# A change to a kernel

A Trainium2 kernel in Tile. Each change is traced through the code before it is run; then its result is given, and at the end why.

## The inputs

From the reference program:

~~~python
D_MODEL = 1024
BATCH = 1
SEQ = 128
DEPTH = 1
DEC_BATCH = 1
DEC_SEQ = 512
PAST_LEN = 128
GRID_W = 64
MLA_HEADS = 8
QK_NOPE = 128
QK_ROPE = 64
V_HEAD = 128
Q_LORA = 256
KV_LORA = 256
ROPE_BASE = 10000.0
ATTN_BLOCK = 128
SSD_HEADS = 16
SSD_HEADDIM = 64
SSD_INNER = SSD_HEADS * SSD_HEADDIM
SSD_GROUPS = 4
SSD_STATE = 64
SSD_CONV = 3
SSD_CHUNK = 128
SSD_CONV_DIM = SSD_INNER + 2 * SSD_GROUPS * SSD_STATE
D_FF = 2816
FFN_CONV = 3
EPS = 1e-6
IN_SPLITS = (Q_LORA, KV_LORA, QK_ROPE, SSD_INNER, SSD_INNER, SSD_GROUPS * SSD_STATE,
             SSD_GROUPS * SSD_STATE, 2 * SSD_HEADS, D_MODEL, D_MODEL)
IN_COLS = Q_LORA + KV_LORA + QK_ROPE + 2 * SSD_INNER + 2 * SSD_GROUPS * SSD_STATE + 2 * SSD_HEADS + 2 * D_MODEL
kernel_name = "hybrid_mla_ssd_convffn_diffusion_step"
~~~

The reference program's inputs, by name, type and shape:

~~~text
x_prompt: float32 [1, 128, 1024]
x_sample: float32 [1, 512, 1024]
c: float32 [1, 1024]
cache_ckv: float32 [1, 1, 128, 256]
cache_krope: float32 [1, 1, 128, 64]
state_ssd: float32 [1, 1, 2, 16, 64, 64]
c_ctx: float32 [1024]
w_ada: float32 [1, 1024, 6144]
b_ada: float32 [1, 6144]
norm_attn_g: float32 [1, 1024]
w_in: float32 [1, 1024, 5216]
q_norm_g: float32 [1, 256]
kv_norm_g: float32 [1, 256]
w_uq: float32 [1, 256, 1536]
w_ukv: float32 [1, 256, 2048]
w_o_mla: float32 [1, 1024, 1024]
ssd_conv_w: float32 [1, 3, 1536]
ssd_conv_b: float32 [1, 1536]
ssd_dt_bias: float32 [1, 2, 16]
ssd_A_log: float32 [1, 2, 16]
ssd_D: float32 [1, 16]
ssd_norm_g: float32 [1, 1024]
w_o_ssd: float32 [1, 1024, 1024]
w_out: float32 [1, 1024, 1024]
norm_ffn_g: float32 [1, 1024]
w_up: float32 [1, 1024, 5632]
ffn_conv_w: float32 [1, 3, 5632]
ffn_conv_b: float32 [1, 5632]
w_down: float32 [1, 2816, 1024]
final_norm_g: float32 [1024]
~~~

## The kernel

This version passes the check below.

~~~python
import math
from contextlib import ExitStack
import numpy as np
import concourse.bass as bass
import concourse.tile as tile
from concourse import mybir
from concourse._compat import with_exitstack
F32 = mybir.dt.float32
F32R = mybir.dt.float32r
AF = mybir.ActivationFunctionType
ALU = mybir.AluOpType
AX = mybir.AxisListType
D = 1024
NP = 128
NS = 512
T = NP + NS
CTX = 128
KD = D // 128
H = 8
HP = H // 2
SH = 16
NG = 4
NC = T // 128
DFF = 2816
NF = DFF // 128
HALF = 384
GRID_W = 64
EPS = 1e-6
RAW = 4
WARM = 40
WARM2 = 8
ROWS = 8
NR1 = 4
SCALE = 1.0 / math.sqrt(192)
L0 = 512 - HALF
V_GATT, V_GFFN, V_GFIN, V_BADA = 0, 8, 16, 24
V_GQ, V_GKV, V_GSSD, V_DSSD = 72, 74, 76, 84
V_CW, V_CB = 92, 128
V_FW, V_FB = 140, 272
V_DTB, V_ALOG, V_EPS, V_END = 316, 348, 380, 381
@with_exitstack
def trunk_kernel(ctx: ExitStack, tc: tile.TileContext, a: dict):
    nc = tc.nc
    PE, ACT, DVE, POOL = nc.tensor, nc.scalar, nc.vector, nc.gpsimd
    cp = ctx.enter_context(tc.tile_pool(name="cp", bufs=1))
    ws = ctx.enter_context(tc.tile_pool(name="ws", bufs=2))
    pg = ctx.enter_context(tc.tile_pool(name="pg", bufs=21))
    pp = ctx.enter_context(tc.tile_pool(name="pp", bufs=2, space=bass.MemoryType.PSUM))
    uid = [0]
    def nm(s):
        uid[0] += 1
        return f"{s}{uid[0]}"
    def page(dt=F32, pool=None):
        return (pool or pg).tile([128, T], dt, tag="pgr", name=nm("pg"))
    def stage():
        return pg.tile([128, T], F32, tag="stg", name=nm("st"), bufs=2)
    def big():
        return pp.tile([128, 1024], F32, tag="big", name=nm("big"), bufs=2)
    def small():
        return pp.tile([128, 512], F32, tag="sm", name=nm("sm"), bufs=4)
    def f(x):
        return x.bitcast(F32)
    def sub(eng, out, x, hi):
        eng.tensor_tensor(out, x, f(hi), ALU.subtract)
    def split(hi, lo, src, eng=None):
        ACT.copy(hi, src)
        sub(eng or DVE, lo, src, hi)
    wn = [0]
    def wpair(pool=None, bufs=2):
        p = pool or ws
        return (
            p.tile([128, 1024], F32R, tag="whi", name=nm("whi"), bufs=bufs),
            p.tile([128, 1024], F32R, tag="wlo", name=nm("wlo"), bufs=bufs),
        )
    def wload(src, n, eng=None, pair=None):
        raw = ws.tile([128, 1024], F32, tag="raw", name=nm("raw"), bufs=RAW)
        nc.sync.dma_start(raw[:, :n], src)
        hi, lo = pair or wpair()
        split(hi[:, :n], lo[:, :n], raw[:, :n], eng or POOL)
        return hi, lo
    def mm3(outs, hi, lo, rhs, first, last):
        plan = [(hi, rhs[0]), (hi, rhs[1]), (lo, rhs[0])]
        for i, (w, r) in enumerate(plan):
            for o, s in outs:
                PE.matmul(o, w, r[:, s], start=first and i == 0, stop=last and i == 2)
    def halves(ps):
        return [(ps[:, L0:512], slice(0, HALF)), (ps[:, 512 : 512 + T - HALF], slice(HALF, T))]
    def mid(ps):
        return ps[:, L0 : L0 + T]
    GROUPS = ((0, slice(0, NP)), (1, slice(NP, T)))
    cv = cp.tile([128, KD, 2], F32)
    nc.scalar.dma_start(cv, a["cvec"])
    vec = cp.tile([128, V_END], F32)
    cons = cp.tile([128, 6 * 128], F32)
    ident, ones, le, ge, gt, lt = (cons[:, i * 128 : (i + 1) * 128] for i in range(6))
    gtr = cp.tile([128, 128], F32R)
    ltr = cp.tile([128, 128], F32R)
    eps = vec[:, V_EPS : V_EPS + 1]
    mod = cp.tile([128, 48, 2], F32)
    a1 = cp.tile([128, 8, 2], F32)
    a2 = cp.tile([128, 8, 2], F32)
    def sumsq(sqs, c):
        ps = small()
        for i in range((c.stop - c.start) // 128):
            o = c.start + i * 128
            for n, sq in enumerate(sqs):
                PE.matmul(ps[:, i : i + 1], sq[:, o : o + 128], ones[:, 0:1], start=n == 0, stop=n == len(sqs) - 1)
        return ps
    def rstd_cols(ps, n, nt):
        st = ws.tile([128, 8], F32, tag="rst", name=nm("rst"), bufs=2)[:, 0:nt]
        ACT.activation(st, ps[:, 0:nt], AF.Sqrt, bias=eps, scale=1.0 / n)
        DVE.reciprocal(st, st)
        return st
    def diag(dg, st):
        for i in range(st.shape[1]):
            DVE.tensor_scalar(dg[:, i * 128 : (i + 1) * 128], ident, st[:, i : i + 1], None, ALU.mult)
    def rstd_rows(ps, n, c):
        w = c.stop - c.start
        dg = ws.tile([128, HALF], F32, tag="dg", name=nm("dg"), bufs=1)[:, 0:w]
        diag(dg, rstd_cols(ps, n, w // 128))
        rp = small()[:, 0:w]
        PE.matmul(rp, ones, dg, start=True, stop=True)
        return rp
    dummy = cp.tile([128, 1], F32)
    def sqrt_table(x):
        ACT.activation(dummy, x[:, 0:1], AF.Sqrt)
    PARTS = (slice(0, HALF), slice(HALF, T))
    def rstd_full(sq, n, out, dg):
        st = rstd_cols(sumsq([sq], slice(0, T)), n, NC)
        diag(dg, st)
        for c in PARTS:
            rp = small()[:, 0 : c.stop - c.start]
            PE.matmul(rp, ones, dg[:, c], start=True, stop=True)
            ACT.copy(out[:, c], rp)
    def add_sq(acc, x, sq):
        ACT.activation(sq, x, AF.Square)
        if acc is not None:
            POOL.tensor_tensor(sq, sq, acc, ALU.add)
        return sq
    def ada_mm(js, raws=None):
        n = len(js)
        ps = small()
        for i, j in enumerate(js):
            raw = raws[i] if raws else ws.tile([128, 1024], F32, tag="raw", name=nm("raw"), bufs=RAW)
            nc.sync.dma_start(raw, a["w_ada"][j])
            for s in range(2):
                for g in range(4):
                    k = 2 * g + s
                    PE.matmul(
                        ps[32 * g : 32 * g + 32, i * 128 : (i + 1) * 128],
                        cs[:, k, :],
                        raw[:, k * 128 : (k + 1) * 128],
                        start=s == 0,
                        stop=s == 1,
                        tile_position=(0, 32 * g),
                    )
        sb = raw[:, 0 : n * 128]
        ACT.copy(sb, ps[:, 0 : n * 128])
        return ps, sb
    def ada_sum(js, ps, sb):
        n = len(js)
        pt = ps[:, 256 : 256 + n * 128]
        for i in range(n):
            c = slice(i * 128, (i + 1) * 128)
            PE.transpose(pt[:, c], sb[:, c], ident)
        st = ws.tile([128, 2, 2], F32, tag="adast", name=nm("adast"), bufs=2)
        DVE.tensor_reduce(st[:, 0:n, :], pt.rearrange("p (i g r) -> p i r g", g=4, r=32)[:, :, 0:2, :], AX.X, ALU.add)
        for i, j in enumerate(js):
            DVE.tensor_scalar(mod[:, j, :], st[:, i, :], vec[:, V_BADA + j : V_BADA + j + 1], None, ALU.add)
    def ada_rows(tiles, tile, nraw):
        crow = []
        for r in range(2):
            t = tile("crow", 2)
            nc.sync.dma_start(t, a["crow"][r : r + 1, :].to_broadcast([128, D]))
            ACT.activation(t, t, AF.Silu)
            crow.append(t)
        left = list(tiles)
        def step(after):
            j = left.pop(0)
            raw = tile("araw", nraw)
            nc.sync.dma_start(raw, a["w_adar"][j - 16])
            with tc.issue_after(after.ins):
                for r in range(2):
                    out = raw if r else tile("junk", 1)
                    DVE.scalar_tensor_tensor(out, raw, 1.0, crow[r], ALU.mult, ALU.mult, accum_out=mod[:, j, r : r + 1])
                DVE.tensor_scalar(mod[:, j, :], mod[:, j, :], vec[:, V_BADA + j : V_BADA + j + 1], None, ALU.add)
        return step
    def scale_col(out, sc, g):
        DVE.tensor_scalar(out, sc, 1.0, vec[:, g : g + 1], ALU.add, ALU.mult)
    def modulate(xn, acol, sh, hi, lo, eng):
        for r, s in GROUPS:
            DVE.tensor_scalar(xn[:, s], xn[:, s], acol[:, r : r + 1], sh[:, r : r + 1], ALU.mult, ALU.add)
        ACT.copy(hi, xn)
        sub(eng, lo, xn, hi)
    xn = []
    sqp = ctx.enter_context(ExitStack())
    tmp = sqp.enter_context(tc.tile_pool(name="tmp", bufs=3))
    warm = tmp.tile([128, 512], F32R, name="warm", bufs=1)
    wps = small()
    def warm_up(n):
        for _ in range(n):
            PE.matmul(wps, warm[:, 0:128], warm, start=True, stop=True)
    def ada_h(k):
        js = (8 + k, k)
        parts[k] = (js, *ada_mm(js, [tmp.tile([128, 1024], F32, tag="araw", name=nm("araw"), bufs=8) for _ in range(2)]))
    def ada_col(k):
        if k < ROWS:
            ada_sum(*parts.pop(k))
        scale_col(a1[:, k, :], mod[:, 8 + k, :], V_GATT + k)
    def make_h(k):
        (POOL if k in (3, 5) else DVE).tensor_tensor(xn[k], xn[k], r, ALU.mult)
        hi, lo = page(F32R), page(F32R)
        modulate(xn[k], a1[:, k, :], mod[:, k, :], hi, lo, POOL if k in (1, 3, 5) else DVE)
        hT.append((hi, lo))
    def first_raw(src, n):
        raw = ws.tile([128, 1024], F32, tag="raw", name=nm("raw"), bufs=RAW)[:, 0:n]
        nc.sync.dma_start(raw, src)
        return [t[:, 0:n] for t in wpair(tmp, 3)] + [raw]
    def first_split(w):
        split(w[0], w[1], w[2], POOL)
    parts = {}
    hT = []
    kv = [page(), page()]
    krdt = cp.tile([128, T], F32)
    cs = cp.tile([128, KD, 32], F32)
    r = tmp.tile([128, T], F32, tag="r", name="r0", bufs=2)
    dg = tmp.tile([128, T], F32, tag="r", name="dg0", bufs=2)
    with tc.manual_schedule(engines={PE.engine, ACT.engine, DVE.engine, nc.sync.engine}):
        DVE.memset(f(warm), 0.0)
        DVE.memset(cs, 0.0)
        ACT.activation(cs[:, :, 0:2], cv, AF.Silu)
        sqrt_table(cs[:, 0, 2:])
        warm_up(WARM)
        for k in range(KD):
            t = page()
            nc.sync.dma_start(t, a["xT"][k])
            xn.append(t)
        nc.sync.dma_start(vec, a["vecs"])
        nc.sync.dma_start(cons, a["consts"])
        sqs = []
        for k in range(KD):
            sq = tmp.tile([128, T], F32, tag="sq", name=nm("sq"), bufs=5)
            ACT.activation(sq, xn[k], AF.Square)
            sqs.append(sq)
            if k == 3:
                POOL.tensor_tensor(sq, sq, sqs[2], ALU.add)
            elif k != 2 and k:
                DVE.tensor_tensor(sqs[0], sqs[0], sq, ALU.add)
            if k == 6:
                DVE.tensor_tensor(sqs[0], sqs[0], sqs[3], ALU.add)
        st = rstd_cols(sumsq([sqs[0]], slice(0, T)), D, NC)
        diag(dg, st)
        ada_h(0)
        first = [first_raw(a["w_ckv"][0], 1024)]
        first_split(first[0])
        first.append(first_raw(a["w_ckv"][1], 1024))
        first.append(first_raw(a["w_krdt"], 768))
        for c in PARTS:
            rp = small()[:, 0 : c.stop - c.start]
            PE.matmul(rp, ones, dg[:, c], start=True, stop=True)
            ACT.copy(r[:, c], rp)
        first_split(first[1])
        ada_col(0)
        make_h(0)
        first_split(first[2])
        outs3 = [halves(big()), halves(big()), [(small()[:, 0:HALF], slice(0, HALF)), (small()[:, 0 : T - HALF], slice(HALF, T))]]
        ada_h(1)
        warm_up(WARM2)
        ada_col(1)
        make_h(1)
        for k in range(KD):
            if k + 2 < ROWS:
                ada_h(k + 2)
            for (hi, lo, _), outs in zip(first, outs3):
                m = hi.shape[1] // KD
                s = slice(k * m, (k + 1) * m)
                mm3([(o[:m], c) for o, c in outs], hi[:, s], lo[:, s], hT[k], k == 0, k == KD - 1)
            if k + 2 < KD:
                ada_col(k + 2)
                make_h(k + 2)
    for dst, outs in zip(kv + [krdt[:96]], outs3):
        for o, c in outs:
            ACT.copy(dst[:, c], o[: dst.shape[0]])
    ACT.copy(gtr, gt)
    ACT.copy(ltr, lt)
    sqp.close()
    def proj(src, n=128, m=128):
        hi, lo = wload(src, KD * m)
        ps = big()
        for k in range(KD):
            s = slice(k * m, (k + 1) * m)
            outs = [(o[:m], c) for o, c in halves(ps)]
            mm3(outs, hi[:, s], lo[:, s], hT[k], k == 0, k == KD - 1)
        return ps
    scr = {}
    def spill(name, m, st):
        d = tc.dram_tile([128, T], F32, name=f"scr_{name}{m}")
        nc.sync.dma_start(d, st)
        scr[name, m] = d
    def gate_tile(name, m):
        ps = proj(a["w_" + name][m])
        st = stage()
        ACT.copy(st, mid(ps))
        spill(name, m, st)
    def conv(dst, p, w, b):
        ACT.activation(dst, p, AF.Identity, bias=vec[:, b : b + 1], scale=vec[:, w + 1 : w + 2])
        for lo_, hi_ in ((0, NP), (NP, T)):
            DVE.scalar_tensor_tensor(
                dst[:, lo_ + 1 : hi_], p[:, lo_ : hi_ - 1], vec[:, w : w + 1], dst[:, lo_ + 1 : hi_], ALU.mult, ALU.add
            )
            DVE.scalar_tensor_tensor(
                dst[:, lo_ : hi_ - 1], p[:, lo_ + 1 : hi_], vec[:, w + 2 : w + 3], dst[:, lo_ : hi_ - 1], ALU.mult, ALU.add
            )
    def xbc_tile(m):
        ps = proj(a["w_xbc"][m])
        t = stage()
        conv(t, mid(ps), V_CW + 3 * m, V_CB + m)
        spill("xbc", m, t)
    tiles = [lambda m=m: xbc_tile(m) for m in range(12)]
    tiles += [lambda m=m: gate_tile("gm", m) for m in range(8)]
    per_head = [[] for _ in range(H)]
    for n, fn in enumerate(tiles):
        per_head[n * H // len(tiles)].append(fn)
    att = ExitStack()
    ost = ExitStack()
    op = ost.enter_context(tc.tile_pool(name="op", bufs=8, side="right"))
    awk = ExitStack()
    ap = awk.enter_context(tc.tile_pool(name="ap", bufs=1))
    cos = ap.tile([128, NS], F32)
    nc.scalar.dma_start(cos, a["rope"][0])
    sin = ap.tile([128, NS], F32)
    nc.scalar.dma_start(sin, a["rope"][1])
    swap = [(i + 16) % 32 for i in range(32)]
    def rope(x, pool, n=128):
        sw = pool.tile([128, NS], F32, tag="sw", name=nm("sw"))
        xs = x[:n, NP:T]
        DVE.stream_shuffle(sw[:n], xs, swap)
        POOL.tensor_tensor(sw[:n], sw[:n], sin[:n], ALU.mult)
        DVE.tensor_tensor(xs, xs, cos[:n], ALU.mult)
        DVE.tensor_tensor(xs, xs, sw[:n], ALU.add)
    def normed(srcs, gcol, n):
        sqs = []
        for i, t in enumerate(srcs):
            sq = ap.tile([128, T], F32, tag="sq", name=nm("sq"), bufs=2)
            ACT.activation(sq, t, AF.Square)
            sqs.append(sq)
        for c in PARTS:
            rp = rstd_rows(sumsq(sqs, c), n, c)
            for i, t in enumerate(srcs):
                DVE.scalar_tensor_tensor(t[:, c], t[:, c], vec[:, gcol + i : gcol + i + 1], rp, ALU.mult, ALU.mult)
    cq = []
    for i in range(2):
        ps = proj(a["w_cq"][i])
        t = page()
        ACT.copy(t, mid(ps))
        cq.append(t)
    normed(kv, V_GKV, 256)
    KT = T + CTX
    ckv = []
    for i in range(2):
        nc.scalar.dma_start(a["out_ckv"][i], kv[i][:, 0:NP])
        hi = ap.tile([128, KT], F32R, name=nm("ckvh"))
        lo = ap.tile([128, KT], F32R, name=nm("ckvl"))
        split(hi[:, 0:T], lo[:, 0:T], kv[i])
        c = ap.tile([128, CTX], F32, tag="cctx", name=nm("cctx"))
        nc.scalar.dma_start(c, a["cckvT"][i])
        split(hi[:, T:KT], lo[:, T:KT], c)
        ckv.append((hi, lo))
    normed(cq, V_GQ, 256)
    cqs = []
    for i in range(2):
        hi = ap.tile([128, T], F32R, name=nm("cqh"))
        lo = ap.tile([128, T], F32R, name=nm("cql"))
        split(hi, lo, cq[i])
        cqs.append((hi, lo))
    nc.scalar.dma_start(a["out_kr"], krdt[0:64, 0:NP])
    kr = page()
    DVE.tensor_copy(kr[0:64], krdt[0:64])
    rope(kr, ap, 64)
    nc.scalar.dma_start(kr[64:128], kr[0:64])
    krc = ap.tile([128, CTX], F32, tag="cctx", name="krc")
    nc.scalar.dma_start(krc, a["ckrT"])
    krs = (ap.tile([128, KT], F32R, name="krh"), ap.tile([128, KT], F32R, name="krl"))
    split(krs[0][:, 0:T], krs[1][:, 0:T], kr)
    split(krs[0][:, T:KT], krs[1][:, T:KT], krc)
    oT = []
    def attend(q, qr, k, v, hh, qs, ks, out, ntile):
        nk = (ks.stop - ks.start) // 128
        probs = []
        rr = slice(64 * hh, 64 * hh + 64)
        for t in range(ntile):
            qc = slice(qs + 128 * t, qs + 128 * t + 128)
            w = min(nk * 128, 320)
            parts = []
            for n0 in range(0, nk * 128, w):
                ps = small()
                parts.append((ps[:, 0:w], slice(ks.start + n0, ks.start + n0 + w)))
            mm3(parts, q[0][:, qc], q[1][:, qc], k, True, False)
            for w_, k_, rows in ((qr, krs[0], slice(0, 128)), (qr, krs[1], rr)):
                for sv, sl in parts:
                    PE.matmul(sv, w_[rows, qc], k_[rows, sl], start=False, stop=k_ is krs[1])
            st = ap.tile([128, 8], F32, tag="st", name=nm("st"), bufs=6)
            n = len(parts)
            for i, (sv, _) in enumerate(parts):
                DVE.reduce_max(st[:, i : i + 1], sv, AX.X)
            DVE.tensor_scalar(st[:, 2:3], st[:, 0:1], st[:, n - 1 : n], -SCALE, ALU.max, ALU.mult)
            p = ap.tile([128, 640], F32, tag="p", name=nm("p"), bufs=4)
            pv = p[:, 0 : nk * 128]
            for i, (sv, _) in enumerate(parts):
                ACT.activation(
                    p[:, i * w : (i + 1) * w], sv, AF.Exp, bias=st[:, 2:3], scale=SCALE, accum_out=st[:, 4 + i : 5 + i]
                )
            if n == 2:
                DVE.tensor_tensor(st[:, 4:5], st[:, 4:5], st[:, 5:6], ALU.add)
            DVE.reciprocal(st[:, 3:4], st[:, 4:5])
            DVE.tensor_scalar(pv, pv, st[:, 3:4], None, ALU.mult)
            probs.append(p)
        n = 128 * ntile
        po = small()
        for kt in range(nk):
            pt = small()
            for t in range(ntile):
                PE.transpose(pt[:, t * 128 : (t + 1) * 128], probs[t][:, kt * 128 : (kt + 1) * 128], ident)
            ph = ap.tile([128, 512], F32R, tag="pth", name=nm("pth"), bufs=2)
            pl = ap.tile([128, 512], F32R, tag="ptl", name=nm("ptl"), bufs=2)
            split(ph[:, :n], pl[:, :n], pt[:, :n])
            vt = ks.start // 128 + kt
            vc = slice(128 * hh, 128 * hh + 128)
            mm3([(po[:, :n], slice(0, n))], v[0][:, vt, vc], v[1][:, vt, vc], (ph, pl), kt == 0, kt == nk - 1)
        ACT.copy(out, po[:, :n])
    def lowrank(wh, wl, off, src, n, evac):
        w = n // 2
        parts = [(small()[:, 0:w], slice(j * w, j * w + w)) for j in range(2)]
        for i in range(2):
            s = slice(off + 128 * i, off + 128 * i + 128)
            mm3(parts, wh[:, s], wl[:, s], src[i], i == 0, i == 1)
        for p, c in parts:
            evac(p, c)
    for fn in per_head[0]:
        fn()
    per_head[0] = []
    for hp in range(HP):
        uh, ul = wload(a["w_rv"][hp], 768, DVE)
        qrt = ap.tile([128, T], F32, tag="sq", name=nm("qrt"), bufs=2)
        lowrank(uh, ul, 0, cqs, T, lambda p, c: ACT.copy(qrt[:, c], p))
        rope(qrt, ap)
        qrd = ap.tile([128, T], F32, tag="sq", name=nm("qrd"), bufs=2)
        nc.sync.dma_start(qrd[64:128], qrt[0:64])
        nc.sync.dma_start(qrd[0:64], qrt[64:128])
        qrs = []
        for hh in range(2):
            qr = ap.tile([128, T], F32R, tag=f"qr{hh}", name=nm("qr"))
            own, dup = slice(64 * hh, 64 * hh + 64), slice(64 - 64 * hh, 128 - 64 * hh)
            ACT.copy(qr[own], qrt[own])
            ACT.copy(qr[dup], qrd[dup])
            sub(POOL, qr[dup], qrd[dup], qr[dup])
            qrs.append(qr)
        v = (
            ap.tile([128, 6, 256], F32R, tag="vh", name=nm("vh")),
            ap.tile([128, 6, 256], F32R, tag="vl", name=nm("vl")),
        )
        for t2 in range(3):
            ps = small()
            for j in range(2):
                tc_ = slice((2 * t2 + j) * 128, (2 * t2 + j + 1) * 128)
                for i in range(2):
                    s = slice(256 + 256 * i, 512 + 256 * i)
                    mm3([(ps[:, j * 256 : (j + 1) * 256], s)], ckv[i][0][:, tc_], ckv[i][1][:, tc_], (uh, ul), i == 0, i == 1)
            pv = ps.rearrange("p (j n) -> p j n", j=2)
            split(v[0][:, 2 * t2 : 2 * t2 + 2, :], v[1][:, 2 * t2 : 2 * t2 + 2, :], pv)
        for hh in range(2):
            h = 2 * hp + hh
            uh, ul = wload(a["w_qk"][h], 512, DVE)
            q = (ap.tile([128, T], F32R, tag="qh", name=nm("qh")), ap.tile([128, T], F32R, tag="ql", name=nm("ql")))
            lowrank(uh, ul, 0, cqs, T, lambda p, c: split(q[0][:, c], q[1][:, c], p))
            k = (ap.tile([128, KT], F32R, tag="kh", name=nm("kh")), ap.tile([128, KT], F32R, tag="kl", name=nm("kl")))
            lowrank(uh, ul, 256, ckv, KT, lambda p, c: split(k[0][:, c], k[1][:, c], p))
            o = page(F32, op)
            oT.append(o)
            attend(q, qrs[hh], k, v, hh, 0, slice(0, NP), o[:, 0:NP], 1)
            attend(q, qrs[hh], k, v, hh, NP, slice(NP, KT), o[:, NP:T], 4)
            for fn in per_head[h]:
                fn()
    awk.close()
    swk = ExitStack()
    sd = swk.enter_context(tc.tile_pool(name="sd", bufs=1))
    op2 = att.enter_context(tc.tile_pool(name="op2", bufs=16))
    for h in range(H):
        o = (page(F32R, op2), page(F32R, op2))
        split(o[0], o[1], oT[h])
        oT[h] = o
    ost.close()
    xst = ExitStack()
    xp = xst.enter_context(tc.tile_pool(name="xp", bufs=8, side="right"))
    ps = small()
    for c in range(NC):
        PE.transpose(ps[:, c * 96 : (c + 1) * 96], krdt[:96, c * 128 : (c + 1) * 128], ident[:96, :96])
    dtr = ps[:, 0 : NC * 96].rearrange("p (c n) -> p c n", c=NC)[:, :, 64:96]
    S3 = [128, NC, 32]
    dt = sd.tile(S3, F32)
    e1 = sd.tile(S3, F32)
    e2 = sd.tile(S3, F32)
    e3 = sd.tile(S3, F32)
    DVE.tensor_tensor(dt, dtr, vec[:, V_DTB : V_DTB + 32].unsqueeze(1).to_broadcast(S3), ALU.add)
    ACT.activation(e1, dt, AF.Abs)
    ACT.activation(e1, e1, AF.Exp, scale=-1.0)
    DVE.tensor_scalar(e2, e1, 2.0, None, ALU.add)
    DVE.reciprocal(e2, e2)
    DVE.tensor_tensor(e1, e1, e2, ALU.mult)
    DVE.tensor_tensor(e2, e1, e1, ALU.mult)
    DVE.tensor_scalar(e3, e2, 1.0 / 17, None, ALU.mult)
    for n in (15, 13, 11, 9, 7, 5, 3):
        DVE.scalar_tensor_tensor(e3, e3, 1.0 / n, e2, ALU.add, ALU.mult)
    DVE.scalar_tensor_tensor(e3, e3, 1.0, e1, ALU.add, ALU.mult)
    DVE.tensor_scalar(dt, dt, 0.0, None, ALU.max)
    DVE.scalar_tensor_tensor(dt, e3, 2.0, dt, ALU.mult, ALU.add)
    ea = sd.tile([128, 32], F32)
    ACT.activation(ea, vec[:, V_ALOG : V_ALOG + 32], AF.Exp)
    dA = sd.tile(S3, F32)
    DVE.scalar_tensor_tensor(dA, dt, -1.0, ea.unsqueeze(1).to_broadcast(S3), ALU.mult, ALU.mult)
    dAh = sd.tile(S3, F32R)
    dAl = sd.tile(S3, F32R)
    split(dAh, dAl, dA)
    ps = small()
    PE.matmul(ps[:, 0:80], le, dA[:, :, 0:16], start=True, stop=True)
    PE.matmul(ps[:, 80:160], ge, dA[:, :, 16:32], start=True, stop=True)
    PE.matmul(ps[:, 160:320], ones, dA.rearrange("p c n -> p (c n)"), start=True, stop=True)
    ac = sd.tile(S3, F32)
    for d in range(2):
        DVE.tensor_copy(ac[:, :, 16 * d : 16 * d + 16], ps[:, 80 * d : 80 * d + 80].rearrange("p (c n) -> p c n", c=NC))
    tot = ps[:, 160:320].rearrange("p (c n) -> p c n", c=NC)
    cdec = sd.tile(S3, F32)
    ACT.activation(cdec, tot, AF.Exp)
    wd = sd.tile(S3, F32)
    DVE.tensor_tensor(wd, tot, ac, ALU.subtract)
    ACT.activation(wd, wd, AF.Exp)
    DVE.tensor_tensor(wd, wd, dt, ALU.mult)
    ACT.activation(ac, ac, AF.Exp)
    eh = sd.tile([128, NC, 64], F32R)
    split(eh[:, :, 0:32], eh[:, :, 32:64], ac)
    ps = small()
    for c in range(4):
        PE.transpose(ps[:64, c * 128 : (c + 1) * 128], f(eh)[:, c + 1, :], ident)
    eT = sd.tile([64, NS], F32R)
    ACT.copy(eT, ps[:64, :])
    self_ = sd.tile([64, SH * 128], F32R, name="sel")
    for q4 in range(4):
        st = page()[:64, 0:512]
        nc.scalar.dma_start(st, a["sel"][:, q4 * 512 : (q4 + 1) * 512])
        DVE.tensor_copy(self_[:, q4 * 512 : (q4 + 1) * 512], st)
    mg = []
    ar = att.enter_context(tc.tile_pool(name="ar", bufs=1))
    ada_next = ada_rows((*range(16, 24), *range(40, 48)), lambda tag, bufs: ar.tile([128, D], F32, tag=tag, name=nm(tag), bufs=bufs), NR1)
    for m in range(8):
        g = page()
        nc.sync.dma_start(g, scr["gm", m])
        ACT.activation(g, g, AF.Sigmoid)
        hi, lo = wload(a["w_o_mla"][m], 1024)
        ps = big()
        for k in range(8):
            s = slice(k * 128, (k + 1) * 128)
            mm3(halves(ps), hi[:, s], lo[:, s], oT[k], k == 0, k == 7)
        t = page()
        ev = DVE.tensor_tensor(t, mid(ps), g, ALU.mult)
        d = tc.dram_tile([128, T], F32, name=f"scr_mg{m}")
        nc.sync.dma_start(d, t)
        mg.append(d)
        for _ in range(2):
            ada_next(ev)
    att.close()
    ssd = ExitStack()
    sp = swk.enter_context(tc.tile_pool(name="sp", bufs=1))
    def k2(dt=F32):
        return sp.tile([128, 512], dt, tag="k2", name=nm("k2"), bufs=9)
    xb = []
    for m in range(12):
        t = page(F32, xp) if m < 8 else sp.tile([128, T], F32, tag="bc", name=nm("bc"), bufs=4)
        nc.sync.dma_start(t, scr["xbc", m])
        ACT.activation(t, t, AF.Silu)
        xb.append(t)
    xtok = [sp.tile([128, D], F32, name=f"xtok{c}") for c in range(NC)]
    btok = [sp.tile([128, 256], F32, name=f"btok{c}") for c in range(NC)]
    for c in range(NC):
        cc = slice(c * 128, (c + 1) * 128)
        ps = small()
        for j in range(2):
            PE.transpose(ps[:, j * 128 : (j + 1) * 128], xb[8 + j][:, cc], ident)
        ACT.copy(btok[c], ps[:, 0:256])
        for m4 in range(2):
            ps = small()
            for j in range(4):
                PE.transpose(ps[:, j * 128 : (j + 1) * 128], xb[4 * m4 + j][:, cc], ident)
            ACT.copy(xtok[c][:, 512 * m4 : 512 * m4 + 512], ps)
    hf = [sp.tile([128, D], F32, name=f"hf{c}") for c in range(4)]
    nc.scalar.dma_start(hf[0][0:64], a["h0T"][0:64])
    nc.scalar.dma_start(hf[3][64:128], a["h0T"][64:128])
    for c in range(NC):
        for g in range(NG):
            if g % 2 == 0:
                ps = small()
            xw = k2().rearrange("p (d n) -> p d n", d=2)
            for d, eng in enumerate((DVE, POOL)):
                w = wd[:, c, 16 * d + 4 * g : 16 * d + 4 * g + 4].unsqueeze(2).to_broadcast([128, 4, 64])
                eng.tensor_tensor(
                    xw[:, d, :].rearrange("p (h n) -> p h n", h=4),
                    xtok[c][:, 256 * g : 256 * g + 256].rearrange("p (h n) -> p h n", h=4),
                    w,
                    ALU.mult,
                )
            for d in range(2):
                PE.matmul(
                    ps[64 * d : 64 * d + 64, 256 * (g % 2) : 256 * (g % 2) + 256],
                    btok[c][:, 64 * g : 64 * g + 64],
                    xw[:, d, :],
                    start=True,
                    stop=True,
                    tile_position=(0, 64 * d),
                )
            if g % 2 == 0:
                continue
            qc = slice(512 * (g // 2), 512 * (g // 2) + 512)
            if c == 0:
                st = k2()
                ACT.copy(st, ps)
                nc.sync.dma_start(a["out_ssd"][:, qc], st)
            if 0 < c < 4:
                ACT.copy(hf[c][0:64, qc], ps[0:64])
            if c > 1:
                ACT.copy(hf[c - 2][64:128, qc], ps[64:128])
    for s in range(3):
        for d, (i, o) in ((0, (s, s + 1)), (1, (3 - s, 2 - s))):
            rows = slice(64 * d, 64 * d + 64)
            for q2 in range(2):
                t = k2()
                hs = slice(8 * q2, 8 * q2 + 8)
                cs_ = slice(512 * q2, 512 * q2 + 512)
                dec = cdec[rows, i + 1, 16 * d : 16 * d + 16][:, hs].unsqueeze(2).to_broadcast([64, 8, 64])
                DVE.tensor_tensor(
                    t[rows].rearrange("p (h n) -> p h n", h=8),
                    hf[i][rows, cs_].rearrange("p (h n) -> p h n", h=8),
                    dec,
                    ALU.mult,
                )
                DVE.tensor_tensor(hf[o][rows, cs_], hf[o][rows, cs_], t[rows], ALU.add)
    for g in range(NG):
        rows = slice(64 * (g % 2), 64 * (g % 2) + 64)
        bT, cT = xb[8 + g // 2], xb[10 + g // 2]
        cd = page()
        for d in range(2):
            nc.sync.dma_start(cd[64 * d : 64 * d + 64, NP:T], cT[rows, NP:T])
        sl, su = page(), page()
        for c0, c1 in ((0, 1), (1, NC)):
            ps = small()
            for c in range(c0, c1):
                cc = slice(c * 128, (c + 1) * 128)
                PE.matmul(ps[:, (c - c0) * 128 : (c - c0 + 1) * 128], bT[rows, cc], cT[rows, cc], start=True, stop=True)
            n = c1 - c0
            for o, msk in ((sl, le), (su, ge)):
                DVE.tensor_tensor(
                    o[:, c0 * 128 : c1 * 128].rearrange("p (c n) -> p c n", c=n),
                    ps[:, 0 : n * 128].rearrange("p (c n) -> p c n", c=n),
                    msk.unsqueeze(1).to_broadcast([128, n, 128]),
                    ALU.mult,
                )
        W = []
        for c in range(NC):
            B4 = [128, 4, 128]
            def v4(t):
                return t.rearrange("p (h n) -> p h n", h=4)
            def hb(t, d):
                return t[:, c, 16 * d + 4 * g : 16 * d + 4 * g + 4].unsqueeze(2).to_broadcast(B4)
            def rb(t):
                return t.unsqueeze(1).to_broadcast(B4)
            zp = small()
            for i, (d, src, msk, lh) in enumerate(((0, dAh, le, gtr), (0, dAl, le, gtr), (1, dAh, ge, ltr), (1, dAl, ge, ltr))):
                t = k2(F32R)
                if i % 2:
                    for h in range(4):
                        col = 16 * d + 4 * g + h
                        ACT.activation(t[:, h * 128 : (h + 1) * 128], msk, AF.Copy, scale=f(src)[:, c, col : col + 1])
                else:
                    DVE.tensor_tensor(v4(t), rb(msk), hb(f(src), d), ALU.mult)
                PE.matmul(zp, lh, t, start=i == 0, stop=i == 3)
            e = k2()
            ACT.activation(e, zp, AF.Exp)
            w1, w2 = k2(), k2()
            cc = slice(c * 128, (c + 1) * 128)
            DVE.tensor_tensor(v4(w1), rb(sl[:, cc]), hb(dt, 0), ALU.mult)
            POOL.tensor_tensor(v4(w2), rb(su[:, cc]), hb(dt, 1), ALU.mult)
            POOL.tensor_tensor(w1, w1, w2, ALU.add)
            DVE.tensor_tensor(w1, w1, e, ALU.mult)
            W.append(w1)
        for pr in range(2):
            m = 2 * g + pr
            cse = []
            for hh in range(2):
                h = 2 * m + hh
                bp = small()
                PE.matmul(bp, self_[:, h * 128 : (h + 1) * 128], eT, start=True, stop=True)
                t = k2()
                DVE.tensor_tensor(t, bp, cd[:, NP:T], ALU.mult)
                cse.append(t)
            ps0, ps1 = small(), small()
            for c in range(NC):
                ps = ps1 if c else ps0
                oc = slice(max(c - 1, 0) * 128, max(c, 1) * 128)
                for hh in range(2):
                    h = 2 * m + hh
                    hr = slice(64 * hh, 64 * hh + 64)
                    hl = 2 * pr + hh
                    PE.matmul(
                        ps[hr, oc], xtok[c][:, h * 64 : h * 64 + 64], W[c][:, hl * 128 : hl * 128 + 128],
                        start=True, stop=c == 0, tile_position=(0, 64 * hh),
                    )
                if c:
                    for hh in range(2):
                        h = 2 * m + hh
                        hr = slice(64 * hh, 64 * hh + 64)
                        PE.matmul(
                            ps[hr, oc], hf[c - 1][:, h * 64 : h * 64 + 64], cse[hh][:, (c - 1) * 128 : c * 128],
                            start=False, stop=True, tile_position=(0, 64 * hh),
                        )
            dcol = vec[:, V_DSSD + m : V_DSSD + m + 1]
            for pv, cc in ((ps0[:, 0:NP], slice(0, NP)), (ps1, slice(NP, T))):
                DVE.scalar_tensor_tensor(xb[m][:, cc], xb[m][:, cc], dcol, pv, ALU.mult, ALU.add)
    for m in range(8):
        gate_tile("z", m)
    for m in range(8):
        gate_tile("gs", m)
    swk.close()
    yp = ssd.enter_context(tc.tile_pool(name="yp", bufs=16))
    ys = []
    acc = None
    for m in range(8):
        zt = page()
        nc.sync.dma_start(zt, scr["z", m])
        ACT.activation(zt, zt, AF.Silu)
        y = xb[m]
        DVE.tensor_tensor(y, y, zt, ALU.mult)
        acc = add_sq(acc, y, zt)
        hi, lo = page(F32R, yp), page(F32R, yp)
        gc = vec[:, V_GSSD + m : V_GSSD + m + 1]
        ACT.activation(hi, y, AF.Identity, scale=gc)
        DVE.scalar_tensor_tensor(lo, y, gc, f(hi), ALU.mult, ALU.subtract)
        ys.append((hi, lo))
    rs = page()
    rstd_full(acc, D, rs, page())
    xst.close()
    mst = ExitStack()
    mp = mst.enter_context(tc.tile_pool(name="mp", bufs=16, side="right"))
    mer = []
    sxs = ExitStack()
    sx = sxs.enter_context(tc.tile_pool(name="sx", bufs=1, side="right"))
    ada_next = ada_rows(range(24, 40), lambda tag, bufs: sx.tile([128, D], F32, tag=tag, name=nm(tag), bufs=bufs), 2)
    for m in range(8):
        g = page()
        nc.sync.dma_start(g, scr["gs", m])
        ACT.activation(g, g, AF.Sigmoid)
        POOL.tensor_tensor(g, g, rs, ALU.mult)
        t = page()
        nc.sync.dma_start(t, mg[m])
        whi, wlo = wload(a["w_o_ssd"][m], 1024)
        ps = big()
        for k in range(8):
            s = slice(k * 128, (k + 1) * 128)
            mm3(halves(ps), whi[:, s], wlo[:, s], ys[k], k == 0, k == 7)
        DVE.tensor_tensor(g, mid(ps), g, ALU.mult)
        ev = DVE.tensor_tensor(t, t, g, ALU.add)
        hi, lo = page(F32R, mp), page(F32R, mp)
        split(hi, lo, t)
        mer.append((hi, lo))
        ada_next(ev)
    def residual(dst, ps, gcol, src, cols):
        for r, g in GROUPS:
            lo_, hi_ = max(g.start, cols.start), min(g.stop, cols.stop)
            if lo_ < hi_:
                ins = DVE.scalar_tensor_tensor(
                    dst[:, lo_:hi_], ps[:, lo_ - cols.start : hi_ - cols.start], mod[:, gcol, r : r + 1], src[:, lo_:hi_], ALU.mult, ALU.add
                )
        return ins
    KEEP = 3
    def norm_part(acc, sq, c):
        return rstd_rows(sumsq([acc, sq], c), D, c)
    ssd.close()
    hold = ExitStack()
    hp_ = hold.enter_context(tc.tile_pool(name="hold", bufs=1))
    x1, x1d = [], []
    todo = []
    def out_part(m, w, x, sq, c, ps=None):
        ps = (small() if ps is None else ps)[:, 0 : c.stop - c.start]
        for k in range(8):
            s = slice(k * 128, (k + 1) * 128)
            mm3([(ps, c)], w[0][:, s], w[1][:, s], mer[k], k == 0, k == 7)
        ev = residual(x, ps, 16 + m, x, c)
        ACT.activation(sq[:, c], x[:, c], AF.Square)
        return ev
    acc = page()
    for m in range(8):
        x = hp_.tile([128, T], F32, tag="x1", name=nm("x1"), bufs=8)
        nc.sync.dma_start(x, a["xT"][m])
        keep = m >= 8 - KEEP
        w = wload(a["w_out"][m], 1024, pair=wpair(hp_, KEEP) if keep else None)
        sq = acc if m == 0 else page()
        ev = out_part(m, w, x, sq, PARTS[0])
        if keep:
            todo.append((m, w, x, sq))
        else:
            out_part(m, w, x, sq, PARTS[1])
        if m == 2:
            sqrt_table(sq)
        if 0 < m < 7:
            cc = PARTS[0] if keep else slice(0, T)
            POOL.tensor_tensor(acc[:, cc], acc[:, cc], sq[:, cc], ALU.add)
        ada_next(ev)
        scale_col(a2[:, m, :], mod[:, 32 + m, :], V_GFFN + m)
        x1.append(x)
        x1d.append(tc.dram_tile([128, T], F32, name=f"scr_x{m}"))
    h2 = [(page(F32R), page(F32R)) for _ in range(KD)]
    def h2_part(c):
        rp = norm_part(acc, todo[-1][3], c)
        for k in range(KD):
            nc.sync.dma_start(x1d[k][:, c], x1[k][:, c])
            DVE.tensor_tensor(x1[k][:, c], x1[k][:, c], rp, ALU.mult)
            for r, g in GROUPS:
                lo_, hi_ = max(g.start, c.start), min(g.stop, c.stop)
                if lo_ < hi_:
                    xs = x1[k][:, lo_:hi_]
                    DVE.tensor_scalar(xs, xs, a2[:, k, r : r + 1], mod[:, 24 + k, r : r + 1], ALU.mult, ALU.add)
            hi, lo = h2[k]
            ACT.copy(hi[:, c], x1[k][:, c])
            sub(POOL if k % 2 else DVE, lo[:, c], x1[k][:, c], hi[:, c])
    ahead = [big(), big(), small()]
    h2_part(PARTS[0])
    for (m, w, x, sq), ps in zip(todo, ahead):
        out_part(m, w, x, sq, PARTS[1], ps)
        if m < 7:
            POOL.tensor_tensor(acc[:, PARTS[1]], acc[:, PARTS[1]], sq[:, PARTS[1]], ALU.add)
    w = wload(a["w_up"][2], 1024, pair=wpair(hp_, KEEP))
    early = page()
    def early_part(c):
        ps = small()[:, 0 : c.stop - c.start]
        for k in range(8):
            s = slice(k * 128, (k + 1) * 128)
            mm3([(ps, c)], w[0][:, s], w[1][:, s], h2[k], k == 0, k == 7)
        ACT.copy(early[:, c], ps)
    early_part(PARTS[0])
    h2_part(PARTS[1])
    early_part(PARTS[1])
    hold.close()
    sxs.close()
    mst.close()
    fl = ctx.enter_context(tc.tile_pool(name="fl", bufs=28))
    fr = ctx.enter_context(tc.tile_pool(name="fr", bufs=14, side="right"))
    act = []
    for i in range(NF):
        us = []
        for j in range(2):
            if i == 1 and j == 0:
                p = early
            else:
                whi, wlo = wload(a["w_up"][2 * i + j], 1024)
                ps = big()
                p = mid(ps)
                for outs in [[o] for o in halves(ps)] if i == 0 else [halves(ps)]:
                    for k in range(8):
                        s = slice(k * 128, (k + 1) * 128)
                        mm3(outs, whi[:, s], wlo[:, s], h2[k], k == 0, k == 7)
            u = stage() if j else page()
            conv(u, p, V_FW + 3 * (2 * i + j), V_FB + 2 * i + j)
            us.append(u)
        ACT.activation(us[0], us[0], AF.Silu)
        DVE.tensor_tensor(us[0], us[0], us[1], ALU.mult)
        fp = fl if i < 14 else fr if i < 21 else pg
        hi, lo = page(F32R, fp), page(F32R, fp)
        split(hi, lo, us[0])
        act.append((hi, lo))
    x2 = []
    acc = page()
    for m in range(8):
        x = page()
        nc.sync.dma_start(x, x1d[m])
        last = m == 7
        wts = []
        step = 5 if last else 8
        for k0 in range(0, NF, step):
            n = min(step, NF - k0)
            pair = (page(F32R), page(F32R)) if last else None
            wts += [(k0, n, wload(a["w_down"][m][:, k0 * 128 : (k0 + n) * 128], n * 128, pair=pair))]
            if not last:
                if k0 == 0:
                    ps = big()
                outs = halves(ps)
                hi, lo = wts[-1][2]
                for k in range(n):
                    s = slice(k * 128, (k + 1) * 128)
                    mm3(outs, hi[:, s], lo[:, s], act[k0 + k], k0 + k == 0, k0 + k == NF - 1)
        sq = acc if m == 0 else stage()
        if not last:
            residual(x, mid(ps), 40 + m, x, slice(0, T))
            ACT.activation(sq, x, AF.Square)
            if m == 5:
                sqrt_table(sq)
            if m:
                POOL.tensor_tensor(acc, acc, sq, ALU.add)
        x2.append(x)
    x = x2[7]
    for c, ps in zip(PARTS, (small(), big())):
        ps = ps[:, 0 : c.stop - c.start]
        for k0, n, (hi, lo) in wts:
            for k in range(n):
                s = slice(k * 128, (k + 1) * 128)
                mm3([(ps, c)], hi[:, s], lo[:, s], act[k0 + k], k0 + k == 0, k0 + k == NF - 1)
        residual(x, ps, 47, x, c)
        ACT.activation(sq[:, c], x[:, c], AF.Square)
        rp = norm_part(acc, sq, c)
        for m in range(8):
            g = vec[:, V_GFIN + m : V_GFIN + m + 1]
            DVE.scalar_tensor_tensor(x2[m][:, c], x2[m][:, c], g, rp, ALU.mult, ALU.mult)
            nc.sync.dma_start(a["out_y"][m][:, c], x2[m][:, c])
def _consts():
    k = np.arange(128)[:, None]
    i = np.arange(128)[None, :]
    cons = [k == i, np.ones((128, 128), bool), k <= i, k >= i, k > i, k < i]
    cons = np.concatenate([c.astype(np.float32) for c in cons], axis=1)
    r = np.arange(64)[:, None, None]
    h = np.arange(SH)[None, :, None]
    p = np.arange(128)[None, None, :]
    sel = ((r % 32) == h + 16 * (p >= 64)).astype(np.float32).reshape(64, SH * 128)
    n = 16
    t = np.arange(NS)
    inv = np.float32(10000.0) ** (-np.arange(n, dtype=np.float32) / np.float32(n))
    ang = np.stack([(t // GRID_W).astype(np.float32)[None, :] * inv[:, None], (t % GRID_W).astype(np.float32)[None, :] * inv[:, None]])
    ang = np.broadcast_to(ang[None, :, None], (2, 2, 2, n, NS))
    sign = np.array([-1.0, 1.0], np.float32)[None, None, :, None, None]
    cos = np.cos(ang).astype(np.float32).reshape(128, NS)
    sin = (np.sin(ang) * sign).astype(np.float32).reshape(128, NS)
    return cons, sel, np.stack([cos, sin])
def _layout(i):
    f32 = np.float32
    def cols(w, idx=None):
        kk, m = w.shape
        return np.ascontiguousarray(w.reshape(kk // 128, 128, m // 128, 128).transpose(2, 1, 0, 3)).reshape(m // 128, 128, kk)
    def vcol(v):
        return np.asarray(v).reshape(-1, 128).T
    w_in = np.asarray(i["w_in"])[0]
    o = np.cumsum([0, 256, 256, 64, 1024, 1024, 256, 256, 32, 1024, 1024])
    part = [w_in[:, o[j] : o[j + 1]] for j in range(10)]
    cq, ckv, kr, z, xs, bm, cm, dt, gm, gs = part
    krdt = np.concatenate([kr, dt], axis=1)
    d = {}
    d["w_krdt"] = np.ascontiguousarray(krdt.reshape(8, 128, 96).transpose(1, 0, 2)).reshape(128, 768)
    d["w_cq"], d["w_ckv"], d["w_z"], d["w_gm"], d["w_gs"] = (cols(t) for t in (cq, ckv, z, gm, gs))
    d["w_xbc"] = cols(np.concatenate([xs, bm, cm], axis=1))
    w_ada = np.asarray(i["w_ada"])[0]
    d["w_ada"] = cols(np.ascontiguousarray(w_ada[:, : 2 * D]))
    d["w_adar"] = np.ascontiguousarray(w_ada[:, 2 * D :].T).reshape(32, 128, D)
    d["crow"] = np.ascontiguousarray(np.concatenate([np.asarray(i["c_ctx"]).reshape(1, D), np.asarray(i["c"])], axis=0))
    for n in ("w_o_mla", "w_o_ssd", "w_out", "w_down"):
        d[n] = cols(np.asarray(i[n])[0])
    up = np.asarray(i["w_up"])[0].reshape(D, 2, NF, 128).transpose(0, 2, 1, 3).reshape(D, 2 * DFF)
    d["w_up"] = cols(up)
    uq = np.asarray(i["w_uq"])[0].reshape(2, 128, H, 192)
    ukv = np.asarray(i["w_ukv"])[0].reshape(2, 128, H, 256)
    def kt(w, n):
        return w.transpose(2, 1, 0, 3).reshape(-1, 128, 2 * n)
    d["w_qk"] = np.ascontiguousarray(np.concatenate([kt(uq[..., :128], 128), kt(ukv[..., :128], 128)], axis=-1))
    rope_w = kt(np.ascontiguousarray(uq[..., 128:]).reshape(2, 128, HP, 128), 128)
    v_w = kt(np.ascontiguousarray(ukv[..., 128:]).reshape(2, 128, HP, 256), 256)
    d["w_rv"] = np.ascontiguousarray(np.concatenate([rope_w, v_w], axis=-1))
    x = np.concatenate([np.asarray(i["x_prompt"])[0], np.asarray(i["x_sample"])[0]], axis=0)
    d["xT"] = np.ascontiguousarray(x.T).reshape(8, 128, T)
    d["cvec"] = np.ascontiguousarray(
        np.stack([np.asarray(i["c_ctx"]), np.asarray(i["c"])[0]], axis=-1).reshape(8, 128, 2).transpose(1, 0, 2)
    )
    d["cckvT"] = np.ascontiguousarray(np.asarray(i["cache_ckv"])[0, 0].T).reshape(2, 128, CTX)
    ck = np.asarray(i["cache_krope"])[0, 0].T
    d["ckrT"] = np.ascontiguousarray(np.concatenate([ck, ck], axis=0))
    d["h0T"] = np.ascontiguousarray(np.asarray(i["state_ssd"])[0, 0].transpose(0, 3, 1, 2)).reshape(128, D)
    def rep(v):
        return np.broadcast_to(np.asarray(v).reshape(1, 32), (128, 32))
    def taps(w, perm=lambda t: t):
        return np.stack([vcol(perm(w[j])) for j in range(3)], axis=-1).reshape(128, -1)
    def il(v):
        return v.reshape(2, NF, 128).transpose(1, 0, 2).reshape(-1)
    vecs = [
        vcol(i["norm_attn_g"]), vcol(i["norm_ffn_g"]), vcol(i["final_norm_g"]), vcol(i["b_ada"]),
        vcol(i["q_norm_g"]), vcol(i["kv_norm_g"]), vcol(i["ssd_norm_g"]),
        vcol(np.repeat(np.asarray(i["ssd_D"])[0], 64)),
        taps(np.asarray(i["ssd_conv_w"])[0]), vcol(i["ssd_conv_b"]),
        taps(np.asarray(i["ffn_conv_w"])[0], il), vcol(il(np.asarray(i["ffn_conv_b"])[0])),
        rep(i["ssd_dt_bias"]), rep(i["ssd_A_log"]), np.full((128, 1), EPS, f32),
    ]
    d["vecs"] = np.ascontiguousarray(np.concatenate(vecs, axis=1))
    d["consts"], d["sel"], d["rope"] = _consts()
    return d
_OUTS = {
    "out_y": (8, 128, T),
    "out_ckv": (2, 128, NP),
    "out_kr": (64, NP),
    "out_ssd": (128, D),
}
def kernel(**inputs):
    import concourse.bacc as _bacc
    import concourse.tile as _tile
    from concourse.bass_utils import run_bass_kernel_spmd as _run
    arrays = _layout(inputs)
    nc = _bacc.Bacc("TRN2", target_bir_lowering=False, num_devices=1)
    aps = {n: nc.dram_tensor(n, v.shape, F32, kind="ExternalInput").ap() for n, v in arrays.items()}
    for n, s in _OUTS.items():
        aps[n] = nc.dram_tensor(n, s, F32, kind="ExternalOutput").ap()
    with _tile.TileContext(nc) as tc:
        trunk_kernel(tc, aps)
    res = _run(nc, [arrays], core_ids=[0]).results[0]
    y = np.ascontiguousarray(np.asarray(res["out_y"]).reshape(D, T).T)
    ckv = np.ascontiguousarray(np.asarray(res["out_ckv"]).reshape(256, NP).T)
    kr = np.ascontiguousarray(np.asarray(res["out_kr"]).T)
    st = np.asarray(res["out_ssd"]).reshape(2, 64, SH, 64).transpose(0, 2, 3, 1)
    return (
        np.ascontiguousarray(y[:NP])[None],
        np.ascontiguousarray(y[NP:])[None],
        ckv[None, None],
        kr[None, None],
        np.ascontiguousarray(st)[None, None],
    )
~~~

## The check

Each version is built for the chip and then run in the instruction-level simulator with its race detector on. The run must end, and the outputs must be finite and agree with the reference within bounds. A version can fail by a data race, a semaphore race, a deadlock, NaN or inf, wrong values, a read of memory that it has not written, or a refusal by the build. The simulator fills memory that was never written with NaN and refuses most reads of bytes that still belong to an earlier tile. Tile gives a tile its slot at its first write; tiles of one tag take their slots in the order in which the code first writes them, while other ready work may be reordered; a deadlock over slots is found when the kernel is built. The race detector takes semaphore waits and drains, with what follows from them, as order. Queue order serves between TensorE's matmuls and transposes, except in the row-tile case below; on another engine it does not order a compute instruction's write after an earlier compute instruction's read, whatever the distance. It also counts as data races, when nothing orders them, two engines on one PSUM bank and 32-partition quadrant, reads included; two matmuls from different row tiles of one tiling mode into one bank and quadrant; and two Pool instructions in which different Q7 cores both read or both write the same 16 partitions, the cores being counted from each operand's start partition. A wait on an engine's compute instruction covers its earlier compute instructions. Most reads of SBUF or PSUM bytes last written under another tensor's name are refused, padding included.

## Change 1, to the kernel above

~~~diff
--- before.py
+++ after.py
@@ -1,5 +1,5 @@
 import math
-from contextlib import ExitStack
+from contextlib import ExitStack, nullcontext
 import numpy as np
 import concourse.bass as bass
 import concourse.tile as tile
@@ -29,8 +29,10 @@
 RAW = 4
 WARM = 40
 WARM2 = 8
-ROWS = 8
+ROWS = 5
 NR1 = 4
+JCOLS = [j for j in range(16) if j % 8 < ROWS]
+JROWS = [j for j in range(48) if j not in JCOLS]
 SCALE = 1.0 / math.sqrt(192)
 L0 = 512 - HALF
 V_GATT, V_GFFN, V_GFIN, V_BADA = 0, 8, 16, 24
@@ -142,7 +144,7 @@
         ps = small()
         for i, j in enumerate(js):
             raw = raws[i] if raws else ws.tile([128, 1024], F32, tag="raw", name=nm("raw"), bufs=RAW)
-            nc.sync.dma_start(raw, a["w_ada"][j])
+            nc.sync.dma_start(raw, a["w_ada"][JCOLS.index(j)])
             for s in range(2):
                 for g in range(4):
                     k = 2 * g + s
@@ -175,11 +177,11 @@
             ACT.activation(t, t, AF.Silu)
             crow.append(t)
         left = list(tiles)
-        def step(after):
+        def step(after=None):
             j = left.pop(0)
             raw = tile("araw", nraw)
-            nc.sync.dma_start(raw, a["w_adar"][j - 16])
-            with tc.issue_after(after.ins):
+            nc.sync.dma_start(raw, a["w_adar"][JROWS.index(j)])
+            with tc.issue_after(after.ins) if after else nullcontext():
                 for r in range(2):
                     out = raw if r else tile("junk", 1)
                     DVE.scalar_tensor_tensor(out, raw, 1.0, crow[r], ALU.mult, ALU.mult, accum_out=mod[:, j, r : r + 1])
@@ -207,8 +209,9 @@
         if k < ROWS:
             ada_sum(*parts.pop(k))
         scale_col(a1[:, k, :], mod[:, 8 + k, :], V_GATT + k)
+    def norm_x(k):
+        (POOL if k in (3, 5) else DVE).tensor_tensor(xn[k], xn[k], r, ALU.mult)
     def make_h(k):
-        (POOL if k in (3, 5) else DVE).tensor_tensor(xn[k], xn[k], r, ALU.mult)
         hi, lo = page(F32R), page(F32R)
         modulate(xn[k], a1[:, k, :], mod[:, k, :], hi, lo, POOL if k in (1, 3, 5) else DVE)
         hT.append((hi, lo))
@@ -228,6 +231,7 @@
     with tc.manual_schedule(engines={PE.engine, ACT.engine, DVE.engine, nc.sync.engine}):
         DVE.memset(f(warm), 0.0)
         DVE.memset(cs, 0.0)
+        ACT.activation(dummy, cs[:, 0, 2:3], AF.Silu)
         ACT.activation(cs[:, :, 0:2], cv, AF.Silu)
         sqrt_table(cs[:, 0, 2:])
         warm_up(WARM)
@@ -255,29 +259,47 @@
         first_split(first[0])
         first.append(first_raw(a["w_ckv"][1], 1024))
         first.append(first_raw(a["w_krdt"], 768))
+        ada_col(0)
         for c in PARTS:
             rp = small()[:, 0 : c.stop - c.start]
             PE.matmul(rp, ones, dg[:, c], start=True, stop=True)
             ACT.copy(r[:, c], rp)
         first_split(first[1])
-        ada_col(0)
+        norm_x(0)
         make_h(0)
+        outs3 = [halves(big()), halves(big()), [(small()[:, 0:HALF], slice(0, HALF)), (small()[:, 0 : T - HALF], slice(HALF, T))]]
+        warm_up(WARM2)
+        ada_h(1)
         first_split(first[2])
-        outs3 = [halves(big()), halves(big()), [(small()[:, 0:HALF], slice(0, HALF)), (small()[:, 0 : T - HALF], slice(HALF, T))]]
-        ada_h(1)
-        warm_up(WARM2)
+        norm_x(1)
         ada_col(1)
         make_h(1)
-        for k in range(KD):
-            if k + 2 < ROWS:
-                ada_h(k + 2)
+        def first_mm(k):
             for (hi, lo, _), outs in zip(first, outs3):
                 m = hi.shape[1] // KD
                 s = slice(k * m, (k + 1) * m)
                 mm3([(o[:m], c) for o, c in outs], hi[:, s], lo[:, s], hT[k], k == 0, k == KD - 1)
+        first_mm(0)
+        ada_h(2)
+        ada_h(3)
+        left = []
+        if ROWS < KD:
+            row = ada_rows([8 + j for j in range(ROWS, KD)] + list(range(ROWS, KD)), lambda tag, bufs: tmp.tile([128, D], F32, tag="r" + tag, name=nm(tag), bufs=bufs), 2)
+            left = [row] * (2 * (KD - ROWS))
+        for k in range(1, KD):
+            if k > 1 and k + 2 < ROWS:
+                ada_h(k + 2)
+            if k == 1:
+                norm_x(2)
+                ada_col(2)
+                make_h(2)
+            first_mm(k)
             if k + 2 < KD:
+                norm_x(k + 2)
                 ada_col(k + 2)
                 make_h(k + 2)
+                if left:
+                    left.pop(0)()
     for dst, outs in zip(kv + [krdt[:96]], outs3):
         for o, c in outs:
             ACT.copy(dst[:, c], o[: dst.shape[0]])
@@ -952,8 +974,8 @@
     d["w_cq"], d["w_ckv"], d["w_z"], d["w_gm"], d["w_gs"] = (cols(t) for t in (cq, ckv, z, gm, gs))
     d["w_xbc"] = cols(np.concatenate([xs, bm, cm], axis=1))
     w_ada = np.asarray(i["w_ada"])[0]
-    d["w_ada"] = cols(np.ascontiguousarray(w_ada[:, : 2 * D]))
-    d["w_adar"] = np.ascontiguousarray(w_ada[:, 2 * D :].T).reshape(32, 128, D)
+    d["w_ada"] = cols(w_ada)[JCOLS]
+    d["w_adar"] = np.ascontiguousarray(w_ada.T).reshape(48, 128, D)[JROWS]
     d["crow"] = np.ascontiguousarray(np.concatenate([np.asarray(i["c_ctx"]).reshape(1, D), np.asarray(i["c"])], axis=0))
     for n in ("w_o_mla", "w_o_ssd", "w_out", "w_down"):
         d[n] = cols(np.asarray(i[n])[0])
~~~

### Trace

1. The hunks, in order.
 - The import gains `nullcontext`. `ROWS` goes from 8 to 5, and `JCOLS` and `JROWS` are new.
 - `ada_mm` indexes `a["w_ada"]` through `JCOLS`. `step` takes an optional `after` and indexes `a["w_adar"]` through `JROWS`.
 - `make_h` loses its first multiply, which becomes `norm_x`.
 - A dummy Silu on `cs[:, 0, 2:3]` is added on ACT.
 - `ada_col(0)` moves ahead of the `PARTS` loop. `outs3`, `warm_up(WARM2)`, `ada_h(1)` and `first_split(first[2])` are reordered.
 - The main loop is rebuilt around `first_mm`. It creates `ada_rows` with tags `rcrow`, `raraw` and `rjunk` in `tmp`, and one `left.pop(0)()` per trip.
 - `_layout` packs `w_ada` and `w_adar` by the two lists.

2. Are the lists and arrays consistent? `JCOLS` is 0..4 and 8..12, 10 entries. `JROWS` is 5, 6, 7, 13, 14, 15, 16..47, 38 entries. `cols(w_ada)` has 48 blocks, of which 10 are picked. The transposed form has 48 blocks of [128, 1024], of which 38 are picked. `ada_h(k)` asks for `(8 + k, k)` with k at most 4, so `JCOLS.index` always finds its entry. The later users ask for 16..47, for example j = 16 at index 6 and j = 47 at index 37. Every index lands on the right block.

3. Does `with tc.issue_after(after.ins) if after else nullcontext():` evaluate `after.ins` on None? The conditional expression chooses first, so a call without an argument takes `nullcontext()`. The inner `left = list(tiles)` is local to `ada_rows` and distinct from the outer `left`. This closes on scoping.

4. Does the dummy Silu read written bytes? `DVE.memset(cs, 0.0)` covers all of `cs` on the line before, and `dummy` is only a sink. ACT reads and writes SBUF, so the operands are legal. Closed.

5. Space, in bytes per partition.
 - `cp`: 64 + 1524 + 3072 + 1024 + 384 + 128 + 4 + 2560 + 1024 = 9784.
 - `ws`: 8192 + 8192 + 16384 + 64 + 1536 + 32 = 34400.
 - `pg`: 23 × 2560 = 58880.
 - `tmp` before: 2048 + 32768 + 5120 + 12800 + 24576 = 77312. It gains two `rcrow`, two `raraw` and one `rjunk`, 5 × 4096 = 20480, for 97792.
 - The sum is 200856. The Trainium skill's SBUF page gives about 208 KiB usable, 212992. More than 11 KiB remain even before small padding, so the pools fit.

6. Can the PSUM tag `sm`, with 4 slots, lock up? `wps` is last used by `warm_up(WARM2)`, which now precedes `ada_h(1)`. `first_mm(0)` first writes the two `small()` tiles of `outs3`, which stay live. `ada_h(2)` and `ada_h(3)` then need the other two. The tile of `ada_h(1)` was released by `ada_col(1)`, which the code puts before `first_mm(0)`. `ada_h(4)` is issued at k = 2, after `ada_col(2)` and `ada_col(3)` at k = 1. No cycle appears.

7. Can `araw`, with 8 slots, lock up? `ada_h(0)` to `ada_h(3)` use 2 each, 8 in all. `ada_h(4)` reuses the pair from `ada_h(0)`, last read in `ada_col(0)`, long before in the order. `raraw` has two slots and its third step waits for the first step's DVE reads, which precede it. No stall.

8. Is `r` written before `norm_x(0)`? The `PARTS` loop with `ACT.copy(r[:, c], rp)` still stands before it. `ada_col(0)` needs `vec` and `ident`, loaded earlier on the sync queue, and the parts from `ada_h(0)`, issued earlier. Closed.

9. Who writes `mod[:, j, :]` for the columns that `ROWS = 5` removes from the matmul route? For k = 5, 6, 7 only `step` writes them. The list is `[8 + j for j in range(ROWS, KD)] + list(range(ROWS, KD))`, that is 13, 14, 15, 5, 6, 7. `ada_rows(...)` itself only loads and activates `crow`; it takes no step. `left` holds six references to `row`. Pops sit at the end of the body, under `if k + 2 < KD`, so at k = 1..5.

10. The trips by hand.
 - k = 1: h2 is made, `first_mm(1)`, h3 is made, and the pop writes `mod[:, 13, :]`.
 - k = 2: `ada_h(4)`, `first_mm(2)`, h4 is made from `mod` 12 and 4, written by `ada_sum`; the pop writes 14.
 - k = 3: `first_mm(3)`, `norm_x(5)`, then `ada_col(5)`. Since 5 is not below `ROWS`, only `scale_col(a1[:, 5, :], mod[:, 13, :], ...)` runs, and 13 is written. Then `make_h(5)` calls `modulate(xn[5], a1[:, 5, :], mod[:, 5, :], ...)`. The pop of this trip comes after it and writes 15.

11. Has anything written `mod[:, 5, :]` by then? `mod` is a `cp` tile with no memset. `ada_sum` wrote 0..4 and 8..12, and the steps wrote 13 and 14. Column 5 is written only by the fourth pop, at k = 4. The DVE line `DVE.tensor_scalar(xn[:, s], xn[:, s], acol[:, r : r + 1], sh[:, r : r + 1], ...)` therefore takes `sh` from bytes no instruction has written. DVE is in the manual schedule, and Tile derives dependencies in trace order, so the later write is a write after this read and cannot be pulled ahead of it.

12. The remaining trips agree. At k = 4 `make_h(6)` reads column 6 with only 13, 14, 15 done. At k = 5 `make_h(7)` reads column 7, and the fifth pop then writes 6. Only five pops occur, so column 7 is never written at all. For k = 5..7 the scale columns 13..15 are ready in time, but the shift columns are not.

13. Weighing. Space, PSUM slots, indexing and scope close. The read of `mod[:, 5, :]` before any write is certain on every schedule and comes first in time; columns 6 and 7 repeat it. The unwritten bytes hold NaN, which would spread through `hT[5]` into every projection, but the unwritten read is the origin. The forecast is a failure as a read of never-written memory, with NaN as the alternative label for the same event.

Verdict before the run: it reads memory that it has not written, or goes out of bounds (chance of passing: 3 in 100).

### Result

The version read memory that it had not written, or went out of bounds.

~~~text
RuntimeError: Attempt to read data for sbuf tensor mod_73 (id: 11) accessed memory that's uninitialized
~~~

## Trying a fix

Step 11 found this fault: the tensor `mod_73` in the message is the `cp` tile `mod`, and its column 5 is read unwritten by `make_h(5)`. Two pops per trip supply 13, 14, then 15, 5, then 6, 7, so each column precedes its reader and step 12's are cured too.

~~~diff
--- before.py
+++ after.py
@@ -300,4 +300,5 @@
                 make_h(k + 2)
                 if left:
+                    left.pop(0)()
                     left.pop(0)()
     for dst, outs in zip(kv + [krdt[:96]], outs3):
~~~

All six steps end by trip 3: column 5 is written in trip 2, columns 6 and 7 at the end of trip 3, ahead of `make_h(6)` and `make_h(7)`. Six entries divide by two, so no pop meets an empty list. Tags and slots stay the same, and no space is added. For their slots, `raraw` refills wait only for earlier DVE steps. The remaining risk is a later fault that the aborted run hid. Chance of passing: 90 in 100.

The patched version passed the check.

The run confirms that two pops per trip let the whole check pass, and that it finds no second fault behind the first; the patched version was not run on a chip. The patch cures the fault: each of the six columns is written before its first reader, including column 7, which had no pop. The change's row route stays; given up is its spread of one row step per trip, since the six steps now fall in trips 1 to 3. A new list order alone would not do: with one pop at the end of each of trips 1 to 5, only five of the six entries are ever taken.

## Why change 1 failed

The rule is the checker's: most reads of bytes never written are refused, and this DVE read of `mod[:, 5, :]` is one. Waits derived in trace order keep a read ahead of a later write; they cannot supply a write that comes too late or not at all.

The same `modulate` call of `make_h` stands in the passing kernel. There `ROWS = 8`, so `ada_sum(*parts.pop(k))` runs for each k before it, fed by `ada_h` for all eight k, and both the scale and the shift column are written together.

The result on a chip would be wrong as well: by the code, `mod` has no other initial write, so shift 7 is whatever SBUF holds, and shifts 5 and 6 are read before their writes. Not run.

The trace in hindsight. Steps 9 to 11 decided the case: the order of the six entries, then the trips up to `make_h(5)`; step 12 adds the unwritten column 7, which the same fault explains. The words of step 1, one `left.pop(0)()` per trip, are loose: trips 6 and 7 pop nothing, as step 9 says. Recounted: `JCOLS` has 10 entries and `JROWS` 38; the pools sum to 9784 + 34400 + 58880 + 97792 = 200856 bytes, about 12,000 below the about 208 KiB.

The first result shows that the build got through, which settles the space doubt of step 5 and the slot doubts of steps 6 and 7 as far as building goes. The patched version passed with the same pools and tags, and its values agree with the reference, which bears out the indexing of step 2. The message does not say which column was read; that part rests on the trace.

To carry over. When a loop's values move to a queue drained inside the loop, list which trip writes each entry and which trip first reads it, and compare the number of pops with the number of entries.
